# A change to a kernel

A Trainium2 kernel in Tile. Each change is traced through the code before it is run; then its result is given, and at the end why.

## The inputs

From the reference program:

~~~python
D_MODEL = 1024
BATCH = 1
SEQ = 256
DEPTH = 1
HEAD_DIM = 64
N_HEADS_DIL = 8
N_HEADS_MOBA = 8
N_HEADS_SELF = N_HEADS_DIL + N_HEADS_MOBA
DIL_WIDTH = N_HEADS_DIL * HEAD_DIM
MOBA_WIDTH = N_HEADS_MOBA * HEAD_DIM
MIX_WIDTH = DIL_WIDTH + MOBA_WIDTH
DILATION_PAIRS = ((128, 1), (512, 4), (2048, 16))
MOBA_BLOCK = 256
MOBA_TOPK = 3
MOBA_QCHUNK = 16
N_BUCKETS = 32
MAX_DISTANCE = 2048
N_MEM = 256
N_HEADS_MEM = 4
HEAD_DIM_MEM = D_MODEL // N_HEADS_MEM
D_FF = 2816
CONV_WIDTH = 3
EPS = 1e-6
NEG_INF = -1e30
DEPTH_2 = 2
GRID_W = 64
CTX_LEN = 256
GLA_HEADS = 4
GLA_DK = 64
GLA_DV = 128
GLA_QK = GLA_HEADS * GLA_DK
GLA_V = GLA_HEADS * GLA_DV
GLA_RANK = 16
GLA_TAU = 16.0
GLA_CHUNK = 64
MLA_HEADS = 4
MLA_D_NOPE = 128
MLA_D_ROPE = 64
MLA_D_V = 128
MLA_D_CQ = 384
MLA_D_CKV = 128
MLA_SCALE = (MLA_D_NOPE + MLA_D_ROPE) ** -0.5
NA_HEADS = 16
NA_HEAD_DIM = 64
NA_KH = 8
NA_KW = 16
ROPE_BASE = 10000.0
Q_BLOCK = 128
N_EVEN = (DEPTH_2 + 1) // 2
N_ODD = DEPTH_2 // 2
def setup_inputs(seed=0):
    out = dict(first_inputs(seed))
    for name, value in second_inputs(seed + 1).items():
        if name != "x":
            out[name + "_2"] = value
    return out
def setup_inputs(seed=0):
    import zlib
    import numpy as np
    out = dict(_drawn_inputs(seed))
    spreads = {}
    factors = {'g_out_dil': 4.93,
     'g_out_moba': 4.853,
     'g_cross': 8.0,
     'g_mem': 8.0,
     'g_ffn': 4.575,
     'conv_b': 6.712,
     'gla_norm_g_2': 8.0,
     'mla_q_norm_g_2': 8.0,
     'mla_kv_norm_g_2': 8.0,
     'na_rpb_2': 5.12}
    for name, (base, spread) in spreads.items():
        noise = np.random.default_rng([zlib.crc32(name.encode()), seed]).standard_normal(out[name].shape)
        drawn = base * np.exp(spread * noise) if base else spread * noise
        out[name] = __import__('jax').numpy.asarray(drawn.astype(out[name].dtype))
    for name, factor in factors.items():
        out[name] = (out[name] * factor).astype(out[name].dtype)
    return out
~~~

## The kernel

This version passes the check below. Parts that the changes do not touch are left out, as marked.

~~~python
import math
from contextlib import ExitStack
import numpy as np
import concourse.bass as bass
import concourse.tile as tile
from concourse import mybir
from concourse._compat import with_exitstack
F32 = mybir.dt.float32
F32R = mybir.dt.float32r
AF = mybir.ActivationFunctionType
OP = mybir.AluOpType
AX = mybir.AxisListType
PSUM = bass.MemoryType.PSUM
DRAM = bass.MemoryType.DRAM
P = 128
D = 1024
KD = D // P
S = 256
# ... lines 19 to 22 left out
ALPHA = 4 ** 0.25
MLA_SCALE = 192 ** -0.5
NST = 4
AHEAD = 400
EVAC = 150
GLA_LEVELS = (64, 32, 16, 8, 4, 2, 1)
# ... lines 29 to 48 left out
    rot = np.zeros((P, P), f)
# ... lines 50 to 55 left out
    cos = np.repeat(np.cos(ang).T.astype(f), 2, axis=0)
    sin = np.repeat(np.sin(ang).T.astype(f), 2, axis=0)
    c["rope"] = np.concatenate([rot, np.tile(cos, (2, 1)), np.tile(sin, (2, 1))], axis=1)
# ... lines 59 to 78 left out
    kf, kb, qf, qb, mk = [], [], [], [], []
    for s in GLA_LEVELS:
        same = (tp // s) == (tt // s)
# ... lines 82 to 96 left out
class Net:
# ... lines 98 to 106 left out
    def pool(self, stack, name, bufs=1, **kw):
        kw.setdefault("reuse_waits", "tile")
        return stack.enter_context(self.tc.tile_pool(name=name, bufs=bufs, **kw))
    def t(self, pool, shape, tag, dt=F32, bufs=None):
        kw = {} if bufs is None else {"bufs": bufs}
        return pool.tile(shape, dt, name=self.nm(tag), tag=tag, **kw)
    def pd(self):
        return self.t(self.psd, [P, 512], "d", bufs=4)
    def pm(self):
        return self.t(self.psm, [P, 512], "m", bufs=2)
    def po(self, alt=False):
        return self.t(self.psm, [P, 512], "a" if alt else "o", bufs=1)
    def setup(self):
        nc, ctx = self.nc, self.ctx
        self.su = ExitStack()
        self.cp = self.pool(ctx, "cp")
        self.wst = self.pool(ctx, "wst")
        self.whl = self.pool(ctx, "whl")
        self.tmp = self.pool(ctx, "tmp", bufs=2)
# ... lines 126 to 135 left out
        self.ident, self.flip = (idt[:, i * P:(i + 1) * P] for i in range(2))
# ... lines 137 to 143 left out
        self.ones = {}
        ones = self.t(cp, [P, 4], "ones")
# ... lines 146 to 148 left out
        self.mods = [self.t(cp, [P, 72, 2], f"mods{l}") for l in range(2)]
# ... lines 150 to 154 left out
    def v(self, name, i, n=1):
        o = _VOFF[name] + i
        return self.vec[:, o:o + n]
# ... lines 158 to 160 left out
        st = self.t(self.wst, [P, 1024], "st", bufs=NST)
        hi = self.t(self.whl, [P, 1024], "hi", F32R, bufs=3)
        lo = self.t(self.whl, [P, 1024], "lo", F32R, bufs=3)
# ... lines 164 to 172 left out
        for k0 in range(0, kc, step):
# ... lines 174 to 181 left out
        nc.tensor.matmul(ps, lhi, rhi, start=first, stop=False)
        nc.tensor.matmul(ps, lhi, rlo, start=False, stop=False)
        nc.tensor.matmul(ps, llo, rhi, start=False, stop=last)
    def feat(self, w, kc, c0, blocks, x, T0, T1):
        ps = [self.pd() for _ in blocks]
        ncols = sum(blocks)
        for k0, (hi, lo) in self.units(w, kc, c0, ncols):
            o = 0
            for p, m in zip(ps, blocks):
                for k in range(hi.shape[1]):
                    self.mm3(p[:m, :T1 - T0], (hi[:, k, o:o + m], lo[:, k, o:o + m]),
                             (x[0][k0 + k][:, T0:T1], x[1][k0 + k][:, T0:T1]), k0 + k == 0, k0 + k == kc - 1)
                o += m
        return ps
    def toks(self, w, kc, c0, ncols, x, nt, t0=0):
        ps = [self.pd() for _ in range(nt)]
        for k0, (hi, lo) in self.units(w, kc, c0, ncols):
            for t, p in enumerate(ps, t0):
                for k in range(hi.shape[1]):
                    self.mm3(p[:, :ncols], tuple(x[i][k0 + k][:, t * P:(t + 1) * P] for i in range(2)),
                             (hi[:, k], lo[:, k]), k0 + k == 0, k0 + k == kc - 1)
        return ps
    def hilo(self, pool, n, T, tag):
        r = []
        for part in ("hi", "lo"):
            t = self.t(pool, [P, n, T], tag + part, F32R)
            r.append([t[:, c, :] for c in range(n)])
        return tuple(r)
    def split(self, hi, lo, src):
        self.nc.scalar.copy(hi, src)
        self.nc.vector.tensor_sub(lo, src, hi.bitcast(F32))
    def colsum(self, accs, n, T):
        nc = self.nc
        ps = self.pm()
# ... lines 216 to 220 left out
    def spread(self, col, T):
        nc = self.nc
        ps = self.pm()
        for i in range(T // P):
            nc.tensor.matmul(ps[:, i * P:(i + 1) * P], col[:, i:i + 1].to_broadcast([P, P]), self.ident,
                             start=True, stop=True)
        return ps
    def rsqrt_cols(self, ps, n, mul=None):
        nc = self.nc
        c = self.t(self.tmp, [P, 16], "rc")
        nc.vector.tensor_scalar(c[:, :n], ps[:, :n], EPS, None, op0=OP.add)
        r = self.t(self.tmp, [P, 16], "rr")
        nc.gpsimd.tensor_tensor(r[:, :n], c[:, :n], self.half[:, :n], op=OP.pow)
        if mul is not None:
            nc.gpsimd.tensor_scalar(r[:, :n], r[:, :n], mul, None, op0=OP.mult)
        return r
# ... lines 237 to 250 left out
    def rms(self, chunks, n, T, mul=None):
        r = self.rsqrt_cols(self.colsum(self.sumsq(chunks, T), n, T), T // P, mul)
        return self.spread(r, T)
    def rms_apply(self, chunks, n, T, gains, his, los):
        rs = self.rms(chunks, n, T)
        for z, g, hi, lo in zip(chunks, gains, his, los):
            u = self.t(self.tmp, [P, S], "u", bufs=3)
            self.nc.vector.scalar_tensor_tensor(u[:, :T], z, g, rs[:, :T], op0=OP.mult, op1=OP.mult)
            self.split(hi, lo, u[:, :T])
# ... lines 260 to 262 left out
        acc = self.t(self.tmp, [P, S], "acc", bufs=3)
# ... lines 264 to 270 left out
        rs = self.rms(z, 1024, S)
# ... lines 272 to 276 left out
    def modulate(self, l, j, s, t0, chunks=range(KD)):
# ... lines 278 to 321 left out
        ps = self.po(True)
# ... lines 323 to 341 left out
    def need(self, l, r):
        while self.ada_rows <= 9 * l + r:
            self.late += 1
            self.fill(1)
    def softmax(self, pool, ps, nh, w, pp=None, act=False, pitch=None):
        nc = self.nc
        psv = ps[:, :nh * (pitch or w)].rearrange("p (h w) -> p h w", h=nh)[:, :, :w]
        nmx = self.t(pool, [P, 2], "nmx", bufs=4)
        nc.vector.tensor_reduce(nmx[:, :nh], psv, axis=AX.X, op=OP.max, negate=True)
        p = self.t(pool, [P, 512], "p", bufs=3) if pp is None else self.t(pp[0], [P, 512], pp[1])
        pv = p[:, :nh * w].rearrange("p (h w) -> p h w", h=nh)
        den = self.t(pool, [P, 2], "den", bufs=4)
        for h in range(nh):
            nc.scalar.activation(pv[:, h], psv[:, h], AF.Exp, bias=nmx[:, h:h + 1], scale=1.0,
                                 accum_out=den[:, h:h + 1])
        rd = self.t(pool, [P, 2], "rd", bufs=4)
        nc.vector.reciprocal(rd[:, :nh], den[:, :nh])
        for h in range(nh):
            if act:
                nc.scalar.activation(pv[:, h], pv[:, h], AF.Copy, scale=rd[:, h:h + 1])
            else:
                nc.gpsimd.tensor_scalar(pv[:, h], pv[:, h], rd[:, h:h + 1], None, op0=OP.mult)
        return pv
# ... lines 365 to 381 left out
    def block1(self):
# ... lines 383 to 388 left out
        with ExitStack() as mm:
# ... lines 390 to 395 left out
            with ExitStack() as st:
                mp = self.pool(st, "mp1", side="right")
# ... lines 398 to 419 left out
    def mix1(self, mp, u, y, g, dv, pts):
        nc, w = self.nc, self.a["w_in"]
        half, i = divmod(g, 2)
        c0 = half * 1536 + i * 256
        tab = self.t(mp, [P, 2, 4, S], "tab", bufs=2)
        for it in range(2):
            src = bass.AP(tensor=dv.tensor, offset=dv.offset + 4 * g * 512 + P * it, ap=[[1, P], [512, 4], [1, S]])
# ... lines 427 to 430 left out
        for n, ps in enumerate(self.feat(w, 8, c0, (P, P), u, 0, S)):
            self.put_q(q, n, ps)
        for n, ps in enumerate(self.feat(w, 8, c0 + 512, (P, P), u, 0, S)):
            self.put_k(k, n, ps, 0, S)
        for t, ps in enumerate(self.toks(w, 8, c0 + 1024, 256, u, 2)):
            self.put_v(v[:, t], ps)
        for n in range(2):
            po = self.po(n == 1)
            pt = pts[n]
            for it in range(2):
# ... lines 441 to 447 left out
                ptp = self.pm()
# ... lines 449 to 453 left out
                src = ptp[:, :2 * nj * P].rearrange("p (h j i) -> p h j i", h=2, j=nj)
                hi, lo = (x.rearrange("p (h j) i -> p h j i", h=2)[:, :, :nj, it * P:(it + 1) * P] for x in pt)
# ... lines 456 to 474 left out
    def mem1(self, mp, u, mu, h, uh, ul, km, vm):
# ... lines 476 to 483 left out
        for hd in range(4):
            pt = self.t(mp, [P, 2, S], "ptm", bufs=2)
            ptp = self.pm()
# ... lines 487 to 496 left out
            po = self.po()
# ... lines 498 to 507 left out
    def ffn1(self, mp, u, h, uh, ul):
        nc, a = self.nc, self.a
        hh = self.hilo(mp, KF, S, "h")
# ... lines 511 to 514 left out
        for j in range(11):
            sg = []
            for n, ps in enumerate(self.feat(a["w_gate"], 8, j * 256, (P, P), u, 0, S)):
                c = 2 * j + n
                cv = self.t(self.tmp, [P, 512], "hf")[:, :S]
                nc.scalar.activation(cv, ps[:, :S], AF.Identity, bias=self.v("conv_b", c),
                                     scale=self.v("conv_w", 44 + c))
# ... lines 522 to 536 left out
        rs = self.rms(h, 1024, S, mul=ALPHA)
        for c in range(KD):
            nc.vector.scalar_tensor_tensor(h[c], h[c], self.v("g_final", c), rs[:, :S], op0=OP.mult, op1=OP.mult)
            self.modulate(0, 0, 0, 0, (c,))
    @urgent
    def glu(self, hh, c, s, ps, t0, t1):
        T = t1 - t0
        f = self.t(self.tmp, [P, 512], "hf")
        self.nc.vector.tensor_mul(f[:, :T], s[:, :T], ps[:, :T])
        self.split(hh[0][c][:, t0:t1], hh[1][c][:, t0:t1], f[:, :T])
    def swiglu(self, l, which, order, after, rate=0):
# ... lines 548 to 550 left out
        T = len(order) * S
        parts = [(s * S, (s + 1) * S) for s in order]
        u = self.u
        with ExitStack() as st:
            hp = self.pool(st, "hp")
            hh = self.hilo(hp, KF, T, "h")
            for j, t0, t1 in [(j, *p) for p in parts for j in range(2)] + [(j, 0, T) for j in range(2, 11)]:
                self.rate = rate if j > 1 else 0
                sg = []
                for n, ps in enumerate(self.feat(win, 8, j * 256, (P, P), u, t0, t1)):
                    s = self.t(self.tmp, [P, 512], "sg")
                    nc.scalar.activation(s[:, :t1 - t0], ps[:, :t1 - t0], AF.Silu)
                    sg.append(s)
                for n, ps in enumerate(self.feat(win, 8, DFF + j * 256, (P, P), u, t0, t1)):
                    self.glu(hh, 2 * j + n, sg[n], ps, t0, t1)
            self.rate = 0
            self.need(l, 8 if which == 2 else 2)
            for g, t0, t1 in [(g, 0, T) for g in range(2)] + [(g, *p) for p in sorted(parts) for g in (2, 3)]:
                for n, ps in enumerate(self.feat(wout, KF, g * 256, (P, P), hh, t0, t1)):
                    self.gated_add(ps, 2 * g + n, self.hg[l][:, j3 // 2, 2 * g + n, :], t0, t1)
                if g == 3:
                    after(t0 // S)
    @urgent
    def gated_add(self, ps, c, gate, t0, t1):
        for s in range(t0 // S, t1 // S):
# ... lines 576 to 589 stand in the diff
            self.modulate(l, j, s, s * S)
        return after
# ... lines 592 to 598 stand in the diff
        def emit(c, z, rs):
            o = self.t(self.tmp, [P, S], "u", bufs=3)
            self.nc.vector.tensor_mul(o, z, rs)
            self.nc.sync.dma_start(ov[:, c, :], o)
        self.swiglu(1, 2, (0,), lambda s: self.post_ln(0, emit))
        self.su.close()
    def even(self, after):
# ... lines 606 to 713 stand in the diff
            nc.scalar.activation(ab, ps, AF.Abs)
            nc.scalar.activation(ab, ab, AF.Exp, scale=-1.0)
# ... lines 716 to 791 stand in the diff
                    f0 = kq * n1 + c0
                    b0 = (2 + kq) * n1 + c0
                    nc.tensor.matmul(ps[:, :n], ghi[:, t, fsl], cr[:, f0:f0 + n], start=True, stop=False)
# ... lines 795 to 801 stand in the diff
                nc.tensor.matmul(ps[:, i * 256:(i + 1) * 256], ghi[:, t, sl], cr[:, x0:x0 + 256],
# ... lines 803 to 822 stand in the diff
            for hh in range(2):
                r = slice(64 * hh, 64 * hh + 64)
                halves = []
                for b in range(2):
# ... lines 827 to 849 stand in the diff
                    r = slice(64 * hh, 64 * hh + 64)
# ... lines 851 to 886 stand in the diff
        src = ps[:, S - 1::-1]
        for hh in range(2):
            r, o = slice(64 * hh, 64 * hh + 64), slice(64 - 64 * hh, P - 64 * hh)
            t = q[:, 2 * n + hh]
            for d in (r, o):
                nc.scalar.activation(t[d, 0], src[r], AF.Copy, scale=0.125)
                nc.vector.scalar_tensor_tensor(t[d, 1], src[r], 0.125, t[r, 0].bitcast(F32),
                                               op0=OP.mult, op1=OP.subtract)
    @urgent
    def put_k(self, k, n, ps, t0, t1):
        for hh in range(2):
            r, o = slice(64 * hh, 64 * hh + 64), slice(64 - 64 * hh, P - 64 * hh)
            t = k[:, 2 * n + hh, t0:t1]
            self.nc.scalar.copy(t[r], ps[r, :t1 - t0])
            self.nc.vector.tensor_sub(t[o], ps[r, :t1 - t0], t[r].bitcast(F32))
    @urgent
    def put_v(self, v, ps):
        src = ps[:, :256].rearrange("p (a b y) -> p a b y", b=2, y=64)
        dst = v.rearrange("p (a s) y -> p a s y", s=4)
        hi = dst[:, :, 0:4:3, :]
        self.nc.scalar.copy(hi, src)
        self.nc.vector.tensor_sub(dst[:, :, 1:3, :], src, hi.bitcast(F32))
    def scores(self, ps, q, k, hd, it, T, first=True, last=True):
        for x in range(2):
            self.nc.tensor.matmul(ps, q[:, hd, x, it * P:(it + 1) * P], k[:, hd, :T], start=first and x == 0,
                                  stop=last and x == 1)
    def put_p(self, pt, it, ptp):
        src = ptp.rearrange("p (j i) -> p j i", j=4)
        hi, lo = (x[:, :, it * P:(it + 1) * P] for x in pt)
        self.nc.scalar.copy(hi, src)
        self.nc.vector.tensor_sub(lo, src, hi.bitcast(F32))
    def pv(self, po, v, hd, pt, js):
        o = (hd % 2) * S
        for i, j in enumerate(js):
            for x in range(2):
                self.nc.tensor.matmul(po[:, o:o + S], v[:, i, 2 * hd:2 * hd + 2, :], pt[x][:, j, :],
# ... lines 923 to 926 left out
        for hh in range(2):
# ... lines 928 to 938 left out
    def na_table(self, tab, mk, g):
        nc = self.nc
        dv = self.drpb
        for it in range(2):
            for h in range(0, 4, 2):
                st = self.t(self.wst, [P, 1024], "st", bufs=NST)
                for rr in range(2):
                    src = bass.AP(tensor=dv.tensor, offset=dv.offset + (4 * g + h) * 896 + (2 * it + rr) * 128,
# ... lines 947 to 951 left out
    def odd(self, after):
# ... lines 953 to 955 left out
        with ExitStack() as st:
            mp = self.pool(st, "na", side="right")
            mk = self.t(mp, [P, 64], "namask")
# ... lines 959 to 970 left out
            for g in range(4):
                k = self.t(mp, [P, 4, 512], "k", F32R, bufs=2)
                v = self.t(mp, [P, 4, 8, 64], "v", F32R, bufs=2)
                tab = self.t(mp, [P, 2, 4, S], "tab", bufs=2)
# ... lines 975 to 984 left out
                self.na_table(tab, mk, g)
                if g == 3:
                    for c in range(6):
                        self.split(u[0][c][:, :S], u[1][c][:, :S], y[:, c])
                for n in range(2):
                    po = self.po(n == 1)
                    for hh in range(2):
                        hd = 2 * n + hh
                        pt = [self.t(mp, [P, 4, S], "pt" + x, F32R, bufs=2) for x in "hl"]
                        for it in range(2):
                            ps = self.pd() if g == 3 else self.pm()
                            self.scores(ps, q, k, hd, it, 512)
                            nc.vector.tensor_add(ps[:, :S], ps[:, :S], tab[:, it, hd])
                            p = self.softmax(mp, ps, 1, 512, (self.tmp, "hf" if it else "sg"), act=True)
                            ptp = self.pm()
                            for jt in range(4):
                                nc.tensor.transpose(ptp[:, jt * P:(jt + 1) * P], p[:, 0, jt * P:(jt + 1) * P],
                                                    self.ident)
                            self.put_p(pt, it, ptp)
                        self.pv(po, v, hd, pt, range(4))
                    c = 2 * g + n
                    if g < 3:
                        self.put_o(y[:, c], po)
                    else:
# ... lines 1009 to 1015 stand in the diff
    net.setup()
    net.block1()
    net.block2()
_RAW = ["w_in", "w_out", "w_q_mem", "w_kv_mem", "w_o_mem", "w_gate", "w_up", "w_down", "even_w_in_2",
        "gla_wg2_f_2", "gla_bg_f_2", "gla_wg2_b_2", "gla_bg_b_2", "mla_w_uq_2", "mla_w_ukv_2", "even_w_out_2",
        "na_w_in_2", "na_rpb_2", "na_w_out_2"]
_STACKED = ["ada_w_2", "ffn1_w_in_2", "ffn1_w_out_2", "ffn2_w_in_2", "ffn2_w_out_2"]
def layout(inputs):
    g = {k: np.asarray(v) for k, v in inputs.items()}
    arr = {}
    for n in ("x", "mem", "ctx_2"):
        arr[n] = np.ascontiguousarray(g[n][0].T)
    arr["vecs"] = np.ascontiguousarray(
        np.concatenate([g[n].reshape(-1, P).T for n, _ in _VECS], axis=1))
    arr["rel_bias"] = np.ascontiguousarray(g["rel_bias"].T)
    for n in _RAW:
        v = g[n]
        arr[n] = np.ascontiguousarray(v if n.startswith("gla_bg") else v[0])
    for n in _STACKED:
        arr[n] = np.ascontiguousarray(g[n])
    q = arr["mla_w_uq_2"].reshape(384, 2, 2, 192)
    arr["mla_w_uq_2"] = np.ascontiguousarray(
        np.concatenate([q[..., :128].reshape(384, 2, 256), q[..., 128:].reshape(384, 2, 128)], axis=2).reshape(384, 768))
    kv = arr["mla_w_ukv_2"].reshape(128, 4, 256)
    arr["mla_w_ukv_2"] = np.ascontiguousarray(
        np.concatenate([kv[..., :128].reshape(128, 512), kv[..., 128:].reshape(128, 512)], axis=1))
    arr.update(shape_constants())
    return arr
def kernel(**inputs):
# ... lines 1045 to 1050 left out
    for name, v in layout(inputs).items():
# ... lines 1052 to 1058 left out
~~~

## The check

Each version is built for the chip and then run in the instruction-level simulator with its race detector on. The run must end, and the outputs must be finite and agree with the reference within bounds. A version can fail by a data race, a semaphore race, a deadlock, NaN or inf, wrong values, a read of memory that it has not written, or a refusal by the build. The simulator fills memory that was never written with NaN and refuses most reads of bytes that still belong to an earlier tile. Tile gives a tile its slot at its first write; tiles of one tag take their slots in the order in which the code first writes them, while other ready work may be reordered; a deadlock over slots is found when the kernel is built.

## Change 1, to the kernel above

~~~diff
--- before.py
+++ after.py
@@ -576,14 +576,10 @@
             z = self.res[:, c, s * S:(s + 1) * S]
             self.nc.vector.scalar_tensor_tensor(z, ps[:, s * S - t0:(s + 1) * S - t0], gate[:, s:s + 1], z,
                                                 op0=OP.mult, op1=OP.add)
-    def mix_proj(self, l, w, x, ns, after):
-        self.need(l, 5)
-        for s in range(ns):
-            for g in range(4):
-                for n, ps in enumerate(self.feat(w, 8, g * 256, (P, P), x, s * S, (s + 1) * S)):
-                    c = 2 * g + n
-                    self.gated_add(ps, c, self.mods[l][:, 40 + c, :], s * S, (s + 1) * S)
-            after(s)
+    def mix_group(self, l, w, x, s, g):
+        for n, ps in enumerate(self.feat(w, 8, g * 256, (P, P), x, s * S, (s + 1) * S)):
+            c = 2 * g + n
+            self.gated_add(ps, c, self.mods[l][:, 40 + c, :], s * S, (s + 1) * S)
     def then(self, l, j):
         def after(s):
             self.post_ln(s * S)
@@ -592,7 +588,7 @@
     def block2(self):
         self.swiglu(0, 1, (1, 0), self.then(0, 1), 1.1)
         self.even(self.then(0, 2))
-        self.swiglu(0, 2, (0, 1), self.then(1, 0), 1.0)
+        self.swiglu(0, 2, (1, 0), self.then(1, 0), 1.0)
         self.swiglu(1, 1, (0, 1), self.then(1, 1), 1.0)
         self.odd(self.then(1, 2))
         ov = self.out.rearrange("(k p) t -> p k t", p=P)
@@ -606,108 +602,101 @@
         nc, a = self.nc, self.a
         w = a["even_w_in_2"]
         u = self.u
-        with ExitStack() as st:
-            gp = self.pool(st, "gp", side="right")
-            ghi = self.t(gp, [P, 4, 512], "ghi", F32R)
-            glo = self.t(gp, [P, 4, 512], "glo", F32R)
-            qg = self.t(gp, [P, 2, 512], "qg")
-            kg = self.t(gp, [P, 2, 512], "kg")
-            vg = self.t(gp, [P, 4, 512], "vg")
-            rg = self.t(gp, [P, 4, 512], "rg")
-            ym = self.hilo(gp, 4, 512, "ym")
+        with ExitStack() as s0:
+            go = self.pool(s0, "go", side="right")
+            rg = self.t(go, [P, 4, 512], "rg")
+            o = self.t(go, [P, 4, 512], "o")
+            mo = self.pool(s0, "mo", side="right")
+            qn = self.t(mo, [P, 4, 512], "qn")
+            qr = self.t(mo, [P, 2, 512], "qr")
+            kn = self.t(mo, [P, 4, 512], "kn")
+            kr = self.t(mo, [P, 512], "kr")
+            vl = self.t(mo, [P, 4, 512], "vl")
             with ExitStack() as s1:
-                l1 = self.pool(s1, "lat1", side="right")
-                lr = self.t(l1, [33, 512], "lr")
-                nc.vector.memset(lr[32:33, :], 1.0)
-                cq = self.t(l1, [P, 3, 512], "cq")
-                ckv = self.t(l1, [P, 512], "ckv")
-                kr1 = self.t(l1, [64, 512], "kr1")
-                for s in range(2):
+                gp = self.pool(s1, "gp", side="right")
+                ghi = self.t(gp, [P, 4, 512], "ghi", F32R)
+                glo = self.t(gp, [P, 4, 512], "glo", F32R)
+                qg = self.t(gp, [P, 2, 512], "qg")
+                kg = self.t(gp, [P, 2, 512], "kg")
+                vg = self.t(gp, [P, 4, 512], "vg")
+                with ExitStack() as s2:
+                    l1 = self.pool(s2, "lat1", side="right")
+                    lk = self.t(l1, [P, 512], "lk")
+                    nc.vector.memset(lk[32:33, :], 1.0)
+                    cq = self.t(l1, [P, 3, 512], "cq")
+                    ckv = self.t(l1, [P, 512], "ckv")
+                    for s in range(2):
+                        for i in range(2):
+                            for t, ps in enumerate(self.toks(w, 8, 512 + i * 256, 256, u, 2, 2 * s), 2 * s):
+                                nc.vector.tensor_copy(vg[:, t, i * 256:(i + 1) * 256], ps[:, :256])
+                    ps = self.feat(w, 8, 1536, (32, P), u, 0, 512)
+                    nc.scalar.copy(lk[:32, :], ps[0][:32, :])
+                    nc.scalar.copy(cq[:, 0, :], ps[1])
+                    self.gates(lk, ghi, glo)
+                    for n, ps in enumerate(self.feat(w, 8, 1696, (P, P), u, 0, 512)):
+                        nc.scalar.copy(cq[:, 1 + n, :], ps)
+                    ps = self.feat(w, 8, 1952, (P, 64), u, 0, 512)
+                    nc.scalar.copy(ckv, ps[0])
+                    nc.scalar.copy(lk[64:, :], ps[1][:64])
+                    self.latent_norm(lk, cq, ckv, kr)
+                    for n, ps in enumerate(self.feat(w, 8, 0, (P, P), u, 0, 512)):
+                        nc.scalar.activation(qg[:, n, :], ps, AF.Copy, scale=0.125)
+                    for n, ps in enumerate(self.feat(w, 8, 256, (P, P), u, 0, 512)):
+                        nc.scalar.copy(kg[:, n, :], ps)
                     for i in range(2):
-                        for t, ps in enumerate(self.toks(w, 8, 512 + i * 256, 256, u, 2, 2 * s), 2 * s):
-                            nc.vector.tensor_copy(vg[:, t, i * 256:(i + 1) * 256], ps[:, :256])
-                    for i in range(2):
-                        for n, ps in enumerate(self.feat(w, 8, 1024 + i * 256, (P, P), u, s * S, (s + 1) * S)):
-                            nc.scalar.activation(rg[:, 2 * i + n, s * S:(s + 1) * S], ps[:, :S], AF.Silu)
-                ps = self.feat(w, 8, 1536, (32, P), u, 0, 512)
-                nc.scalar.copy(lr[:32, :], ps[0][:32, :])
-                nc.scalar.copy(cq[:, 0, :], ps[1])
-                for n, ps in enumerate(self.feat(w, 8, 1696, (P, P), u, 0, 512)):
-                    nc.scalar.copy(cq[:, 1 + n, :], ps)
-                ps = self.feat(w, 8, 1952, (P, 64), u, 0, 512)
-                nc.scalar.copy(ckv, ps[0])
-                nc.scalar.copy(kr1, ps[1][:64])
-                for n, ps in enumerate(self.feat(w, 8, 0, (P, P), u, 0, 512)):
-                    nc.scalar.activation(qg[:, n, :], ps, AF.Copy, scale=0.125)
-                for n, ps in enumerate(self.feat(w, 8, 256, (P, P), u, 0, 512)):
-                    nc.scalar.copy(kg[:, n, :], ps)
-                self.su.close()
-                mo = self.pool(s1, "mla")
-                qn = self.t(mo, [P, 4, 512], "qn")
-                qr = self.t(mo, [P, 4, 512], "qr")
-                nc.gpsimd.memset(qr, 0.0)
-                kn = self.t(mo, [P, 4, 512], "kn")
-                kr = self.t(mo, [P, 512], "kr")
-                vl = self.t(mo, [P, 4, 512], "vl")
-                with ExitStack() as s2:
-                    lp = self.pool(s2, "lat")
-                    self.even_latent(lp, lr, cq, ckv, kr1, qn, qr, kn, kr, vl, ghi, glo)
-                with ExitStack() as s2:
-                    mp = self.pool(s2, "mlaw")
-                    self.mla(mp, ym, qn, qr, kn, kr, vl)
-            with ExitStack() as gs:
-                yg = self.gla(gs, qg, kg, vg, rg, ghi, glo)
-                self.mix_proj(0, a["even_w_out_2"], (yg[0] + ym[0], yg[1] + ym[1]), 2, after)
-    def rope_rot(self, lp, rope, src, dst_parts):
-        nc = self.nc
+                        for n, ps in enumerate(self.feat(w, 8, 1024 + i * 256, (P, P), u, 0, 512)):
+                            nc.scalar.activation(rg[:, 2 * i + n, :], ps, AF.Silu)
+                    self.su.close()
+                    gc = self.pool(s1, "glac")
+                    cr = self.gla_consts(gc)
+                    with ExitStack() as s3:
+                        self.latent_proj(self.pool(s3, "lat"), cq, ckv, qn, qr, kn, vl)
+                self.gla_core(self.pool(s1, "glaw"), cr, o, qg, kg, vg, ghi, glo)
+            yp = self.pool(s0, "yp", side="right")
+            ym = self.hilo(yp, 4, 512, "ym")
+            yg = self.hilo(yp, 4, 512, "yg")
+            with ExitStack() as s2:
+                mp = self.pool(s2, "mlaw")
+                for hd in range(4):
+                    self.mla(mp, 1, hd, ym, qn, qr, kn, kr, vl)
+                self.gla_norm(1, o, rg, yg)
+                self.gla_norm(0, o, rg, yg)
+                x = yg[0] + ym[0], yg[1] + ym[1]
+                self.need(0, 5)
+                for g in range(4):
+                    self.mla(mp, 0, g, ym, qn, qr, kn, kr, vl)
+                    self.mix_group(0, a["even_w_out_2"], x, 1, g)
+            self.su = ExitStack()
+            self.u = self.hilo(self.pool(self.su, "u2"), KD, 512, "u")
+            after(1)
+            for g in range(4):
+                self.mix_group(0, a["even_w_out_2"], x, 0, g)
+            after(0)
+    def rope_table(self):
+        st = self.t(self.wst, [P, 1024], "st", bufs=NST)
+        self.nc.sync.dma_start(st[:, :640], self.a["rope"])
+        return st[:, :P], st[:, P:P + S], st[:, P + S:P + 2 * S]
+    def rope_rot(self, rope, src, dst):
+        nc = self.nc
+        rot, cos, sin = rope
         ps = self.pm()
-        nc.tensor.matmul(ps[:, :S], rope[:, :P], src[:, :S], start=True, stop=True)
+        nc.tensor.matmul(ps[:, :S], rot, src[:, :S], start=True, stop=True)
         t1 = self.t(self.tmp, [P, S], "u", bufs=3)
-        nc.vector.tensor_mul(t1, src[:, :S], rope[:, P:P + S])
+        nc.vector.tensor_mul(t1, src[:, :S], cos)
         t2 = self.t(self.tmp, [P, S], "u", bufs=3)
-        nc.vector.tensor_mul(t2, ps[:, :S], rope[:, P + S:P + 2 * S])
-        for rows, dst in dst_parts:
-            nc.vector.tensor_add(dst[:, :S], t1[rows], t2[rows])
-            nc.vector.tensor_copy(dst[:, S:512], src[rows, S:512])
-    def even_latent(self, lp, lr, cq, ckv, kr1, qn, qr, kn, kr, vl, ghi, glo):
+        nc.vector.tensor_mul(t2, ps[:, :S], sin)
+        nc.vector.tensor_add(dst[:, :S], t1, t2)
+        nc.vector.tensor_copy(dst[:, S:512], src[:, S:512])
+    def gates(self, lk, ghi, glo):
         nc, a = self.nc, self.a
-        rope = self.t(lp, [P, 640], "rope")
-        nc.sync.dma_start(rope, a["rope"])
-        ps = self.pm()
-        for i in range(2):
-            nc.tensor.matmul(ps[64 * i:64 * i + 64], self.ident[:64, :64], kr1, start=True, stop=True)
-        krf = self.t(self.tmp, [P, 512], "hf")
-        nc.scalar.copy(krf, ps)
-        self.rope_rot(lp, rope, krf, [(slice(0, P), kr)])
-        cqs = self.hilo(lp, 3, 512, "cq")
-        cks = self.hilo(lp, 1, 512, "ck")
-        for s in range(2):
-            ts = slice(s * S, (s + 1) * S)
-            self.rms_apply([cq[:, i, ts] for i in range(3)], 384, S,
-                           [self.v("mla_q_norm_g_2", i) for i in range(3)],
-                           [c[:, ts] for c in cqs[0]], [c[:, ts] for c in cqs[1]])
-            self.rms_apply([ckv[:, ts]], 128, S, [self.v("mla_kv_norm_g_2", 0)],
-                           [cks[0][0][:, ts]], [cks[1][0][:, ts]])
-        for i in range(2):
-            ps = self.feat(a["mla_w_uq_2"], 3, i * 384, (P, P, P), cqs, 0, 512)
-            for n in range(2):
-                nc.scalar.activation(qn[:, 2 * i + n, :], ps[n], AF.Copy, scale=MLA_SCALE)
-            qf = self.t(self.tmp, [P, 512], "hf")
-            nc.scalar.activation(qf, ps[2], AF.Copy, scale=MLA_SCALE)
-            self.rope_rot(lp, rope, qf, [(slice(64 * n, 64 * n + 64), qr[64 * n:64 * n + 64, 2 * i + n, :])
-                                         for n in range(2)])
-        for hd, ps in enumerate(self.feat(a["mla_w_ukv_2"], 1, 0, (P, P, P, P), cks, 0, 512)):
-            nc.scalar.copy(kn[:, hd, :], ps)
-        for t, ps in enumerate(self.toks(a["mla_w_ukv_2"], 1, 512, 512, cks, 4)):
-            nc.vector.tensor_copy(vl[:, t, :], ps)
-        wg = self.t(lp, [33, 512], "wg")
-        nc.gpsimd.memset(wg, 0.0)
+        wg = self.t(self.wst, [P, 1024], "st", bufs=NST)
+        nc.gpsimd.memset(wg[:33, :512], 0.0)
         for i, f in enumerate("fb"):
             nc.sync.dma_start(wg[16 * i:16 * i + 16, 256 * i:256 * i + 256], a[f"gla_wg2_{f}_2"])
             nc.sync.dma_start(wg[32:33, 256 * i:256 * i + 256], a[f"gla_bg_{f}_2"])
-        for t in range(4):
+        for t in (2, 3, 0, 1):
             ps = self.pm()
-            nc.tensor.matmul(ps, lr[:, t * P:(t + 1) * P], wg, start=True, stop=True)
+            nc.tensor.matmul(ps, lk[:33, t * P:(t + 1) * P], wg[:33, :512], start=True, stop=True)
             zn = self.t(self.tmp, [P, 512], "hf")
             nc.vector.tensor_scalar(zn, ps, 0.0, 1.0 / 16, op0=OP.min, op1=OP.mult)
             ab = self.t(self.tmp, [P, 512], "sg")
@@ -716,76 +705,109 @@
             nc.scalar.activation(ab, ab, AF.Ln, bias=1.0)
             nc.vector.scalar_tensor_tensor(zn, ab, -1.0 / 16, zn, op0=OP.mult, op1=OP.add)
             self.split(ghi[:, t, :], glo[:, t, :], zn)
-    def mla(self, mp, ym, qn, qr, kn, kr, vl):
-        nc = self.nc
+    def latent_norm(self, lk, cq, ckv, kr):
+        nc = self.nc
+        rope = self.rope_table()
+        ps = self.pm()
+        for i in range(2):
+            nc.tensor.matmul(ps[64 * i:64 * i + 64], self.ident[64:, 64:], lk[64:, :], start=True, stop=True)
+        krf = self.t(self.tmp, [P, 512], "hf")
+        nc.scalar.copy(krf, ps)
+        self.rope_rot(rope, krf, kr)
         for s in range(2):
-            k0, nk = (0, 4) if s == 0 else (2, 2)
-            w = nk * P
-            ks = slice(k0 * P, k0 * P + w)
-            for hd in range(4):
-                pt = self.t(mp, [P, 4, S], "pt", bufs=3)
-                for it in range(2):
-                    i0 = s * S + it * P
-                    ps = self.pd()
-                    nc.tensor.matmul(ps[:, :w], qn[:, hd, i0:i0 + P], kn[:, hd, ks], start=True, stop=False)
-                    nc.tensor.matmul(ps[:, :w], qr[:, hd, i0:i0 + P], kr[:, ks], start=False, stop=True)
-                    p = self.softmax(mp, ps, 1, w, act=True)
-                    ptp = self.pm()
-                    for jt in range(nk):
-                        nc.tensor.transpose(ptp[:, jt * P:(jt + 1) * P], p[:, 0, jt * P:(jt + 1) * P], self.ident)
-                    nc.vector.tensor_copy(pt[:, :nk, it * P:(it + 1) * P],
-                                          ptp[:, :w].rearrange("p (j i) -> p j i", j=nk))
-                po = self.po()
-                for jt in range(nk):
-                    nc.tensor.matmul(po[:, :S], vl[:, k0 + jt, hd * P:(hd + 1) * P], pt[:, jt, :],
-                                     start=(jt == 0), stop=(jt == nk - 1))
-                f = self.t(self.tmp, [P, S], "u", bufs=3)
-                nc.vector.tensor_copy(f, po[:, :S])
-                self.split(ym[0][hd][:, s * S:(s + 1) * S], ym[1][hd][:, s * S:(s + 1) * S], f)
-    def gla(self, gs, qg, kg, vg, rg, ghi, glo):
+            ts = slice(s * S, (s + 1) * S)
+            for chunks, n, name in (([cq[:, i, ts] for i in range(3)], 384, "mla_q_norm_g_2"),
+                                    ([ckv[:, ts]], 128, "mla_kv_norm_g_2")):
+                rs = self.rms(chunks, n, S)
+                for i, z in enumerate(chunks):
+                    nc.vector.scalar_tensor_tensor(z, z, self.v(name, i), rs[:, :S], op0=OP.mult, op1=OP.mult)
+    def latent_proj(self, lp, cq, ckv, qn, qr, kn, vl):
         nc, a = self.nc, self.a
+        cqs = self.hilo(lp, 3, 512, "cq")
+        cks = self.hilo(lp, 1, 512, "ck")
+        for i in range(3):
+            self.split(cqs[0][i], cqs[1][i], cq[:, i, :])
+        self.split(cks[0][0], cks[1][0], ckv)
+        rope = self.rope_table()
+        for i in range(2):
+            ps = self.feat(a["mla_w_uq_2"], 3, i * 384, (P, P, P), cqs, 0, 512)
+            qf = self.t(self.tmp, [P, 512], "hf")
+            nc.scalar.activation(qf, ps[2], AF.Copy, scale=MLA_SCALE)
+            for n in range(2):
+                nc.scalar.activation(qn[:, 2 * i + n, :], ps[n], AF.Copy, scale=MLA_SCALE)
+            self.rope_rot(rope, qf, qr[:, i, :])
+        for hd, ps in enumerate(self.feat(a["mla_w_ukv_2"], 1, 0, (P, P, P, P), cks, 0, 512)):
+            nc.scalar.copy(kn[:, hd, :], ps)
+        for t, ps in enumerate(self.toks(a["mla_w_ukv_2"], 1, 512, 512, cks, 4)):
+            nc.vector.tensor_copy(vl[:, t, :], ps)
+    def mla(self, mp, s, hd, ym, qn, qr, kn, kr, vl):
+        nc = self.nc
+        k0, nk = (0, 4) if s == 0 else (2, 2)
+        w = nk * P
+        ks = slice(k0 * P, k0 * P + w)
+        r = slice(64 * (hd % 2), 64 * (hd % 2) + 64)
+        pt = self.t(mp, [P, 4, S], "pt", bufs=2)
+        for it in range(2):
+            i0 = s * S + it * P
+            ps = self.pd()
+            nc.tensor.matmul(ps[:, :w], qn[:, hd, i0:i0 + P], kn[:, hd, ks], start=True, stop=False)
+            nc.tensor.matmul(ps[:, :w], qr[r, hd // 2, i0:i0 + P], kr[r, ks], start=False, stop=True)
+            p = self.softmax(mp, ps, 1, w, act=True)
+            ptp = self.pm()
+            for jt in range(nk):
+                nc.tensor.transpose(ptp[:, jt * P:(jt + 1) * P], p[:, 0, jt * P:(jt + 1) * P], self.ident)
+            nc.vector.tensor_copy(pt[:, :nk, it * P:(it + 1) * P],
+                                  ptp[:, :w].rearrange("p (j i) -> p j i", j=nk))
+        po = self.po(hd % 2 == 1)
+        for jt in range(nk):
+            nc.tensor.matmul(po[:, :S], vl[:, k0 + jt, hd * P:(hd + 1) * P], pt[:, jt, :],
+                             start=(jt == 0), stop=(jt == nk - 1))
+        f = self.t(self.tmp, [P, S], "u", bufs=3)
+        nc.vector.tensor_copy(f, po[:, :S])
+        self.split(ym[0][hd][:, s * S:(s + 1) * S], ym[1][hd][:, s * S:(s + 1) * S], f)
+    def gla_norm(self, s, o, rg, yg):
+        nc = self.nc
+        ts = slice(s * S, (s + 1) * S)
+        cps = self.pm()
+        for hd in range(4):
+            q = self.t(self.tmp, [P, S], "acc", bufs=3)
+            nc.scalar.activation(q, o[:, hd, ts], AF.Square)
+            for t in range(2):
+                nc.tensor.matmul(cps[:, hd * 2 + t:hd * 2 + t + 1], q[:, t * P:(t + 1) * P], self.ones[128],
+                                 start=True, stop=True)
+        r = self.rsqrt_cols(cps, 8)
+        for hd in range(4):
+            rb = self.spread(r[:, hd * 2:hd * 2 + 2], S)
+            f = self.t(self.tmp, [P, S], "u", bufs=3)
+            nc.vector.scalar_tensor_tensor(f, o[:, hd, ts], self.v("gla_norm_g_2", 0), rb[:, :S],
+                                           op0=OP.mult, op1=OP.mult)
+            nc.vector.tensor_mul(f, f, rg[:, hd, ts])
+            self.split(yg[0][hd][:, ts], yg[1][hd][:, ts], f)
+    def gla_consts(self, gc):
+        nc = self.nc
+        n = 4 * len(GLA_LEVELS) * P + 512
+        cr = self.t(gc, [P, n], "cm", F32R)
+        for c0 in range(0, n, 1024):
+            st = self.t(self.wst, [P, 1024], "st", bufs=NST)
+            nc.sync.dma_start(st, self.a["gla_c"][:, c0:c0 + 1024])
+            nc.scalar.copy(cr[:, c0:c0 + 1024], st)
+        return cr
+    def gla_core(self, gw, cr, o, qg, kg, vg, ghi, glo):
+        nc = self.nc
         L = len(GLA_LEVELS)
         n1 = L * P
-        go = self.pool(gs, "glao", side="right")
-        o = self.t(go, [P, 4, 512], "o")
-        with ExitStack() as st:
-            self.gla_core(self.pool(st, "glaw"), L, n1, o, qg, kg, vg, ghi, glo)
-        yg = self.hilo(self.pool(gs, "glay", side="right"), 4, 512, "yg")
-        self.su = ExitStack()
-        self.u = self.hilo(self.pool(self.su, "u2"), KD, 512, "u")
-        cps = self.pm()
-        for hd in range(4):
-            q = self.t(self.tmp, [P, 512], "sg")
-            nc.scalar.activation(q, o[:, hd, :], AF.Square)
-            for t in range(4):
-                nc.tensor.matmul(cps[:, hd * 4 + t:hd * 4 + t + 1], q[:, t * P:(t + 1) * P], self.ones[128],
-                                 start=True, stop=True)
-        r = self.rsqrt_cols(cps, 16)
-        for hd in range(4):
-            rb = self.spread(r[:, hd * 4:hd * 4 + 4], 512)
-            f = self.t(self.tmp, [P, 512], "hf")
-            nc.vector.scalar_tensor_tensor(f, o[:, hd, :], self.v("gla_norm_g_2", 0), rb, op0=OP.mult, op1=OP.mult)
-            nc.vector.tensor_mul(f, f, rg[:, hd, :])
-            self.split(yg[0][hd], yg[1][hd], f)
-        return yg
-    def gla_core(self, gw, L, n1, o, qg, kg, vg, ghi, glo):
-        nc, a = self.nc, self.a
-        cr = self.t(gw, [P, 4 * n1 + 512], "cm", F32R)
-        for c0 in range(0, 4 * n1 + 512, 1024):
-            st = self.t(self.wst, [P, 1024], "st", bufs=NST)
-            nc.sync.dma_start(st, a["gla_c"][:, c0:c0 + 1024])
-            nc.scalar.copy(cr[:, c0:c0 + 1024], st)
         mk = self.t(gw, [P, 8, P], "mk")
-        nc.sync.dma_start(mk, a["gla_m"].rearrange("p (l t) -> p l t", l=8))
+        nc.sync.dma_start(mk, self.a["gla_m"].rearrange("p (l t) -> p l t", l=8))
         qiv = self.t(gw, [P, 4, 2, 2, P], "qi")
         kv = self.t(gw, [P, 4, 2, 2, P], "kv")
         dec = self.t(gw, [P, 4, 2, 2], "dec")
         def weights(t, hp):
-            e = self.t(gw, [P, 18, P], "e", bufs=2)
-            ef = e.rearrange("p l i -> p (l i)")
+            ek = self.t(self.whl, [P, 1024], "hi", bufs=3)
+            eq = self.t(self.whl, [P, 1024], "lo", bufs=3)
+            ei = self.t(self.wst, [P, 1024], "st", bufs=NST)
             fsl = slice(hp * P, hp * P + P)
             bsl = slice(256 + hp * P, 256 + hp * P + P)
-            for kq in range(2):
+            for kq, e in enumerate((ek, eq)):
                 for c0, c1 in ((0, 512), (512, n1)):
                     ps = self.pd()
                     n = c1 - c0
@@ -795,7 +817,7 @@
                     nc.tensor.matmul(ps[:, :n], glo[:, t, fsl], cr[:, f0:f0 + n], start=False, stop=False)
                     nc.tensor.matmul(ps[:, :n], ghi[:, t, bsl], cr[:, b0:b0 + n], start=False, stop=False)
                     nc.tensor.matmul(ps[:, :n], glo[:, t, bsl], cr[:, b0:b0 + n], start=False, stop=True)
-                    nc.scalar.activation(ef[:, f0:f0 + n], ps[:, :n], AF.Exp)
+                    nc.scalar.activation(e[:, c0:c1], ps[:, :n], AF.Exp)
             ps = self.pd()
             for i, sl in enumerate((fsl, bsl)):
                 x0 = 4 * n1 + i * 256
@@ -803,20 +825,20 @@
                                  start=True, stop=False)
                 nc.tensor.matmul(ps[:, i * 256:(i + 1) * 256], glo[:, t, sl], cr[:, x0:x0 + 256],
                                  start=False, stop=True)
-            nc.scalar.activation(ef[:, 2 * n1:2 * n1 + 512], ps, AF.Exp)
-            nc.vector.tensor_copy(dec[:, t, hp, 0:1], e[:, 14, P - 1:P])
-            nc.vector.tensor_copy(dec[:, t, hp, 1:2], e[:, 16, 0:1])
+            nc.scalar.activation(ei[:, :512], ps, AF.Exp)
+            ek, eq, ei = (e[:, :n].rearrange("p (l i) -> p l i", i=P) for e, n in ((ek, n1), (eq, n1), (ei, 512)))
+            nc.vector.tensor_copy(dec[:, t, hp, 0:1], ei[:, 0, P - 1:P])
+            nc.vector.tensor_copy(dec[:, t, hp, 1:2], ei[:, 2, 0:1])
             q = qg[:, hp, t * P:(t + 1) * P]
             k = kg[:, hp, t * P:(t + 1) * P]
-            kb = k[:, None, :].to_broadcast([P, L, P])
-            qb = q[:, None, :].to_broadcast([P, L, P])
-            nc.vector.tensor_mul(e[:, 0:L, :], e[:, 0:L, :], kb)
-            nc.gpsimd.tensor_mul(e[:, L:2 * L, :], e[:, L:2 * L, :], qb)
+            nc.vector.tensor_mul(ek, ek, k[:, None, :].to_broadcast([P, L, P]))
+            nc.gpsimd.tensor_mul(eq, eq, q[:, None, :].to_broadcast([P, L, P]))
             for d in range(2):
-                nc.gpsimd.tensor_mul(qiv[:, t, hp, d, :], e[:, 14 + 2 * d, :], q)
-                nc.vector.tensor_mul(e[:, 15 + 2 * d, :], e[:, 15 + 2 * d, :], k)
-            return e
+                nc.gpsimd.tensor_mul(qiv[:, t, hp, d, :], ei[:, 2 * d, :], q)
+                nc.vector.tensor_mul(ei[:, 1 + 2 * d, :], ei[:, 1 + 2 * d, :], k)
+            return ek, eq, ei
         def scores(t, hp, e):
+            ek, eq, ei = e
             q = qg[:, hp, t * P:(t + 1) * P]
             k = kg[:, hp, t * P:(t + 1) * P]
             att = []
@@ -827,23 +849,27 @@
                     ps = self.pd()
                     for i in range(4):
                         l = 4 * b + i
-                        lh, rh = (e[r, l, :], e[r, L + l, :]) if l < L else (k[r], q[r])
+                        lh, rh = (ek[r, l, :], eq[r, l, :]) if l < L else (k[r], q[r])
                         nc.tensor.matmul(ps[:, i * P:(i + 1) * P], lh, rh, start=True, stop=True)
                     am = self.t(self.tmp, [P, 512], ("sg", "hf")[b]).rearrange("p (l i) -> p l i", l=4)
                     nc.vector.tensor_mul(am, ps.rearrange("p (l i) -> p l i", l=4), mk[:, 4 * b:4 * b + 4, :])
                     halves.append(am)
                 x, y = halves
                 nc.gpsimd.tensor_add(x, x, y)
-                z = self.t(gw, [P, P], "att", bufs=4)
+                z = self.t(gw, [P, P], "att", bufs=10)
                 nc.vector.tensor_reduce(z, x.rearrange("p l i -> p i l"), axis=AX.X, op=OP.add)
                 att.append(z)
             ptk = self.pm()
             for d in range(2):
-                nc.tensor.transpose(ptk[:, d * P:(d + 1) * P], e[:, 15 + 2 * d, :], self.ident)
+                nc.tensor.transpose(ptk[:, d * P:(d + 1) * P], ei[:, 1 + 2 * d, :], self.ident)
             kd = self.t(gw, [P, 2, P], "kd", bufs=2)
             nc.vector.tensor_copy(kd.rearrange("p d i -> p (d i)"), ptk[:, :256])
             return att, kd
-        def values(t, hp, att, kd):
+        def carry(t, prev, hp, d):
+            cur = kv[:, t, hp, d, :]
+            nc.vector.scalar_tensor_tensor(cur, kv[:, prev, hp, d, :], dec[:, t, hp, d:d + 1], cur,
+                                           op0=OP.mult, op1=OP.add)
+        def states(t, hp, kd):
             pkv = self.pm()
             for d in range(2):
                 for hh in range(2):
@@ -851,36 +877,38 @@
                     nc.tensor.matmul(pkv[r, d * P:(d + 1) * P], kd[:, d, r],
                                      vg[:, t, (2 * hp + hh) * P:(2 * hp + hh + 1) * P], start=True, stop=True)
             nc.scalar.copy(kv[:, t, hp].rearrange("p d i -> p (d i)"), pkv[:, :256])
+            if t in fwd and t != 1:
+                carry(t, fwd[t], hp, 0)
+            if t == 3:
+                carry(2, 3, hp, 1)
+            elif t == 1:
+                carry(1, 2, hp, 1)
+        def outputs(t, hp, att):
             po = self.po(hp == 1)
             for hh in range(2):
-                nc.tensor.matmul(po[:, hh * P:(hh + 1) * P], vg[:, t, (2 * hp + hh) * P:(2 * hp + hh + 1) * P],
-                                 att[hh], start=True, stop=True)
+                r = slice(64 * hh, 64 * hh + 64)
+                pairs = [(vg[:, t, (2 * hp + hh) * P:(2 * hp + hh + 1) * P], att[hh])]
+                for d, prev in enumerate((fwd, bwd)):
+                    if t in prev:
+                        pairs.append((kv[r, prev[t], hp, d, :], qiv[r, t, hp, d, :]))
+                for i, (lh, rh) in enumerate(pairs):
+                    nc.tensor.matmul(po[:, hh * P:(hh + 1) * P], lh, rh, start=(i == 0), stop=(i == len(pairs) - 1))
             nc.scalar.copy(o[:, 2 * hp:2 * hp + 2, t * P:(t + 1) * P], po[:, :256].rearrange("p (h i) -> p h i", h=2))
+        fwd = {3: 2, 0: 3, 1: 0}
+        bwd = {2: 3, 1: 2, 0: 1}
         items = [(t, hp) for t in (2, 3, 0, 1) for hp in range(2)]
-        es, vs = [], []
+        es, vs = [], {}
         for i in range(len(items) + 2):
             if i < len(items):
                 es.append(weights(*items[i]))
             if 0 < i <= len(items):
-                vs.append(scores(*items[i - 1], es[i - 1]))
+                vs[items[i - 1]] = scores(*items[i - 1], es[i - 1])
             if i > 1:
-                values(*items[i - 2], *vs[i - 2])
-        for d, order in enumerate(((2, 3, 0, 1), (3, 2, 1, 0))):
-            for hp in range(2):
-                prev = None
-                for t in order:
-                    if prev is not None:
-                        po = self.po(hp == 1)
-                        for hh in range(2):
-                            r = slice(64 * hh, 64 * hh + 64)
-                            pq = po if hh == 0 else self.pm()
-                            nc.tensor.matmul(pq[:, :P], prev[r], qiv[r, t, hp, d, :], start=True, stop=True)
-                            oo = o[:, 2 * hp + hh, t * P:(t + 1) * P]
-                            nc.vector.tensor_add(oo, oo, pq[:, :P])
-                        cur = kv[:, t, hp, d, :]
-                        nc.vector.scalar_tensor_tensor(cur, prev, dec[:, t, hp, d:d + 1], cur,
-                                                       op0=OP.mult, op1=OP.add)
-                    prev = kv[:, t, hp, d, :]
+                t, hp = items[i - 2]
+                states(t, hp, vs[t, hp][1])
+                if t in (1, 3):
+                    for x in (t - 1, t):
+                        outputs(x, hp, vs[x, hp][0])
     @urgent
     def put_q(self, q, n, ps):
         nc = self.nc
@@ -1009,7 +1037,10 @@
                         f = self.t(self.tmp, [P, S], "u", bufs=3)
                         self.put_o(f, po)
                         self.split(u[0][c][:, :S], u[1][c][:, :S], f)
-        self.mix_proj(1, a["na_w_out_2"], u, 1, after)
+        self.need(1, 5)
+        for g in range(4):
+            self.mix_group(1, a["na_w_out_2"], u, 0, g)
+        after(0)
 @with_exitstack
 def kernel_body(ctx: ExitStack, tc: tile.TileContext, a, out):
     net = Net(ctx, tc, a, out)
~~~

### Trace

1. Hunks in order.
   - `mix_proj` becomes `mix_group`, which projects one (s, g).
   - `block2`: the second `swiglu` takes order (1, 0).
   - `even`: pools `go`, `mo`, `gp`, `lat1`, `glac`, `lat`, `glaw`, `yp`, `mlaw`. `lr` and `kr1` merge into `lk`, and `qr` shrinks to [P,2,512].
   - `rope_table` and the gate weights `wg` move to tag `st`. `even_latent` is split into `gates`, `latent_norm` and `latent_proj`.
   - `mla` handles one (s, hd), with a 64-row `qr`/`kr` matmul. `gla_norm` handles one s.
   - `weights`: `e` becomes `ek` (tag `hi`), `eq` (tag `lo`) and `ei` (tag `st`).
   - `att` gets bufs=10. `values` and the final recurrence become `carry`, `states` and `outputs`.
   - `odd`: calls `need`, four `mix_group`, then `after(0)`.

2. `mix_group`: `feat(w, 8, g * 256, (P, P), x, s * S, (s + 1) * S)` with the gate at `40 + c` is the old loop body. In `odd` the sequence need, g=0..3, after(0) equals the old ns=1 case. `swiglu` with (1, 0) gives parts (256,512),(0,256) and later `sorted(parts)`. Both halves of `self.u` exist by then. Nothing is lost.

3. Space, KiB per partition, beyond the pools common to both versions.
   - Old: right side 56 (gp) + 12 (lat1), left 34 (mla) + 20.5 (lat) = 122.5, which built.
   - New, phase one: go 16, mo 8+4+8+2+8 = 30, gp 8+8+4+4+8 = 32, lat1 2+6+2 = 10, so 88, plus u 32 = 120.
   - Phase two, after `self.su.close()`: 88 + cr 16 + lat 16 = 120.
   - Phase three: 78 + cr 16 + mk 4 + qi 8 + kv 8 + att 5 + kd 2 = 121, plus 64 bytes of `dec`. In bytes: 123904 + 64 = 123968, against the old 125440.
   - Tail: 46 + 32 + about 14, then 78 + 32 = 110.
   Every phase stays below the old peak. The side stacks close last-in first-out: `lat` before `lat1`, then `glaw`, `glac`, `gp`. `su` is on top of the left side when it closes.

4. `lk` rows: memset writes row 32, `lk[:32]` comes from ps[0], and `lk[64:]` from ps[1][:64]. `gates` reads `lk[:33]` and `latent_norm` reads `lk[64:]`. Are rows 33 to 63 read? No operand covers them. `self.ident[64:, 64:]` is the 64x64 identity on the same rows as `lk[64:]`, and the outputs go to partitions 0-63 and 64-127. Start partitions 0, 32 and 64 are quadrant starts.

5. `wg`: the memset covers [:33,:512], then DMAs fill rows 0-15, 16-31 and 32. The matmul reads exactly `wg[:33, :512]`. `ps` has 512 columns, one bank. Every byte read has a writer.

6. Rope in tag `st` (4 slots). The table is 128+256+256 = 640 columns, matching the DMA `[:, :640]`. In `latent_proj` the table lives across two `feat` calls that also take `st` slots. Can this deadlock? The table holds one slot. Weight tiles in the other three are released once their hi/lo parts are made, which does not depend on rope. Tile takes slots from a free pool, so the next weight tile takes a released one. Strict rotation would be a danger, but the allocation is not described so. No cycle follows, with some residual doubt.

7. `qr`: `rope_rot(rope, qf, qr[:, i, :])` puts head 2i+n at rows 64n. `mla` reads `qr[r, hd // 2]` with r = 64*(hd % 2): hd=3 gives rows 64-127, index 1. `kr` holds the rotated key in both halves, so K=64 gives the same product as the former zero padding. The full-row matmul starts the bank and the half-row one adds; both write all 128 output partitions. Their row groups overlap, so this is not a pair of disjoint row tiles.

8. `latent_norm` scales `z` in place with `rs` from `rms(chunks, n, S)`, for 3 chunks of cq and one of ckv. `latent_proj` then splits them. This is the former `rms_apply` computation; each sum of squares precedes its overwrite, and the tile dependency orders them.

9. `weights`: n1 = 896. `e[:, c0:c1]` covers 0-512 and 512-896, while `cr` still uses f0 = kq*896 + c0. `ei[:, :512]` holds former blocks 14..17, so dec reads 0 and 2, qiv reads 2d and the key decay 1+2d. The generator evaluates its source tuple before rebinding the names. Two items are live at once: 2 of 3 `hi`, 2 of 3 `lo`, 2 of 4 `st`. `scores` item i-1 frees its set without needing item i+1.

10. `att` slots, two per item. Item 0 (2,0) is read by `outputs` at i=4, when item 2 (3,0) reaches `states`. Iteration 5 creates the ninth and tenth tiles for item 4. Iteration 6 needs two more for item 5; item 0's were freed at i=4. Item 2's were also freed at i=4. `kd` with 2 slots: item 2's tile at i=3 follows `states` of item 0 at i=2.

11. Recurrence by hand.
   - Forward: `carry(3,2)` at t=3, `carry(0,3)` at t=0, none at t=1. Output 3 reads kv[2], output 0 reads kv[3], output 1 reads kv[0].
   - Backward: at t=3 `carry(2, 3, hp, 1)`; at t=1 `carry(1, 2, hp, 1)`. Output 2 reads kv[3], output 1 reads kv[2], output 0 reads kv[1].
   Outputs 2 and 3 run after t=3's states and outputs 0 and 1 after t=1's. All match the old orders (2,3,0,1) and (3,2,1,0). The omitted last carries have no reader.

12. `outputs` bank use: the old code gave hh=1 its own bank through `pq = po if hh == 0 else self.pm()`. Now both heads add 64-row products into one bank. The Trainium skill's PSUM page says different row tiles may not write one bank at once. For x=3 the sequence is full, rows 0-63, then full, rows 64-127. Every head starts with the 128-row `att` product, so it lies between the two row tiles and shares row groups with both. The TensorE page states matmuls complete in program order. Also `start=True` of hh=1 clears the bank's bits only after hh=0's group is finished. This holds if same-bank matmuls keep code order; other groups sharing a bank, as in `weights`, need that as well.

13. `gla_norm`: columns hd*2+t run 0..7, `rsqrt_cols(cps, 8)`, and `spread` takes two columns for S=256. s=1 reads o from t=2,3; s=0 from t=0,1. All are written in `glaw`. `cps` is consumed before the spreads need `m` slots.

14. Tail: `mix_group(...,1,g)` reads columns 256-511 of ym and yg, complete by then, while `mla` writes columns 0-255. `u2` opens after `mlaw` closes. `after(1)` and `after(0)` fill both halves of the new `u` before the next `swiglu`. The ada lines that use tag `a` are left out; `need(0,5)` comes before the s=0 heads.

15. Forecast: values, slots and space all close. The riskiest new access is the two row-tile products in one `po` bank, held apart by the full-row first pair `(vg..., att[hh])`. Next is the rope table in an `st` slot. A pass is expected.

Verdict before the run: it passes the check (chance of passing: 77 in 100).

### Result

The version failed with a data race.

~~~text
PsumBankConflict: PSUM bank conflict (core 0): PE WRITE(o1763_10626) and the earlier PE WRITE(o1763_10626) both use PSUM bank 6, partitions 0-31, and nothing orders them: the earlier instruction is PE instruction #6292 and engine PE is only synchronized with PE instructions through #6288. PSUM collision: two Tensor Engine matmuls from different row tiles (stationary operands at SBUF partitions 0 and 64, tiling mode 64x128) write the same PSUM bank quadrant (partitions 0-127 and 0-127) without ordering. The PE array runs different row tiles of one tiling mode concurrently; on trn2 this is NRT error 1004 (PSUM_COLLISION) at 4 or more fp32 columns per matmul and silently wrong sums at 1-2 columns.
Prior Instruction I-10628 :  PE Matmult wait:S[Activation_49]>=781 out=[dt.float32@o1763_10626_set:[[512, 128], [1, 128]]] in=[dt.float32@qi1669_10242_set+1152:[[2048, 64], [1, 128]], dt.float32@kv1670_10243_set+1664:[[2048, 64], [1, 128]]] start_tensor_calc=False stop_tensor_calc=True tile_size=(64, 128) tile_position=(0, 0) 
Current Instruction I-10630 :  PE Matmult out=[dt.float32@o1763_10626_set+128:[[512, 128], [1, 128]]] in=[dt.float32@qi1669_10242_set+132224:[[2048, 64], [1, 128]], dt.float32@kv1670_10243_set+132736:[[2048, 64], [1, 128]]] start_tensor_calc=False stop_tensor_calc=True tile_size=(64, 128) tile_position=(64, 0)  update:S[PE_49]+=6
~~~

## Trying a fix

The message names PE I-10628 (rows from 0) and I-10630 (rows from 64), mode 64x128, both writing bank 6 of one `o` tile. Offset 1152 in `qiv` is 2*512 + 128, and 1664 in `kv` is 3*512 + 128: `outputs(2, 0, ...)`, d=1, previous state 3, heads 0 and 1. The change put both heads' state products into one `po`, at `po[:, hh * P:(hh + 1) * P]`. Step 12 trusted the `att` product between them, I-10629, but it lends no synchronization: PE knows PE only through #6288, and the earlier write is #6292. Disjoint columns do not help. A repair must give each row tile its own bank. Tags `o` and `a` already serve here, so choosing by `hh` adds no load to `m`. The other printed row-tile pairs have separate banks.

~~~diff
--- before.py
+++ after.py
@@ -885,6 +885,6 @@
                 carry(1, 2, hp, 1)
         def outputs(t, hp, att):
-            po = self.po(hp == 1)
             for hh in range(2):
+                po = self.po(hh == 1)
                 r = slice(64 * hh, 64 * hh + 64)
                 pairs = [(vg[:, t, (2 * hp + hh) * P:(2 * hp + hh + 1) * P], att[hh])]
@@ -893,6 +893,6 @@
                         pairs.append((kv[r, prev[t], hp, d, :], qiv[r, t, hp, d, :]))
                 for i, (lh, rh) in enumerate(pairs):
-                    nc.tensor.matmul(po[:, hh * P:(hh + 1) * P], lh, rh, start=(i == 0), stop=(i == len(pairs) - 1))
-            nc.scalar.copy(o[:, 2 * hp:2 * hp + 2, t * P:(t + 1) * P], po[:, :256].rearrange("p (h i) -> p h i", h=2))
+                    nc.tensor.matmul(po[:, :P], lh, rh, start=(i == 0), stop=(i == len(pairs) - 1))
+                nc.scalar.copy(o[:, 2 * hp + hh, t * P:(t + 1) * P], po[:, :P])
         fwd = {3: 2, 0: 3, 1: 0}
         bwd = {2: 3, 1: 2, 0: 1}
~~~

Head 0 now writes only an `o` bank and head 1 only an `a` bank, so the two row tiles never share a live tile. Each slot's next tenant waits for the scalar copy that read the last one, and that copy waits for its matmuls. Columns, values and SBUF space are unchanged; each tag still has one slot, taken and released in code order. What remains is a later fault in `mla` or the tail that this one hid. Chance of passing: 83 in 100.

The patched version passed the check.

The run confirms that separate banks end the conflict and that no second fault follows in the simulator; the patched version was not run on a chip. It cures the fault. Given up are the single copy for both heads and a tag of its own per `hp`; `self.pm()` for head 1 was another place. Two details of the try are off: "Columns" are not "unchanged", since head 1's PSUM columns move from 128-255 to 0-127, and "A repair must give each row tile its own bank" is too strict, since a real wait between the row tiles would also do. The number "I-10629" is inferred from the code order; no message prints it.

## Why change 1 failed

The Trainium skill's PSUM page decides the case: different row tiles may not write one PSUM bank at the same time, and software has to keep them apart. Before the change `pq = po if hh == 0 else self.pm()` did so by giving head 1 its own bank.

The page measured error 1004 at 4 or more columns for writes from different row tiles of one tiling mode; here the full-row `att` product of head 1 stands between the two. Whether this pair overlaps in time was not run.

The trace in hindsight. Step 12 reached the exact place and the exact rule, then closed it wrongly: "Every head starts with the 128-row `att` product, so it lies between the two row tiles" is true of the code, but "This holds if same-bank matmuls keep code order" does not follow from it. That took a matmul between two others, in code order, for a synchronization.

Tile orders these two TensorE accesses to one bank by no more than the queue, and in-order completion of matmuls, also cited there, is not a wait. Queue order is enough for the groups in `weights`, whose operands cover all rows; it is not enough across row tiles of one tiling mode. Step 12 treated the two cases as one.

The step even quoted the removed `pq` line and did not treat its loss as decisive. Step 15 repeated the error by naming the `att` pair as what holds the tiles apart. The counts that decide space, slots and the recurrence, in steps 3, 10 and 11, hold.

To carry over. When a change merges matmuls from different row tiles of one tiling mode, such as 64-row operands at partitions 0 and 64, into one PSUM bank and quadrant, look for a real wait or an explicit drain between the row tiles or give each its own bank. Disjoint columns or a full-row matmul written between them in the code does not count as one.
